# A change to a kernel

A Trainium2 kernel in Tile. Each change is traced through the code before it is run; then its result is given, and at the end why.

## The inputs

From the reference program:

~~~python
D_MODEL = 2048
BATCH = 1
SEQ = 256
DEPTH = 1
N_BRANCH = 4
BRANCH_W = D_MODEL // 4
FOX_HEADS = 8
FOX_HD = BRANCH_W // FOX_HEADS
Q_BLOCK = 128
CONV_W = BRANCH_W
CONV_K = 31
GLA_HEADS = 4
GLA_DK = BRANCH_W // 2
GLA_DV = BRANCH_W
GLA_HK = GLA_DK // GLA_HEADS
GLA_HV = GLA_DV // GLA_HEADS
GLA_RANK = 16
GLA_TEMP = 16.0
GLA_CHUNK = 16
POOL_GROUPS = 4
POOL_GW = BRANCH_W // POOL_GROUPS
POOL_WINDOWS = (2, 4, 8, 16)
D_FF = 5632
FFN_K = 3
EPS = 1e-6
IN_SIZES = (BRANCH_W, BRANCH_W, BRANCH_W, FOX_HEADS,
            2 * CONV_W,
            GLA_DK, GLA_DK, GLA_DV, GLA_RANK, GLA_DV,
            BRANCH_W,
            N_BRANCH * D_MODEL)
D_IN = sum(IN_SIZES)
kernel_name = "hybrid_fox_conformer_gla_pool_block"
_first_inputs = setup_inputs
_narrow_inputs = setup_inputs
~~~

The reference program's inputs, by name, type and shape:

~~~text
x: float32 [1, 256, 2048]
norm1_g: float32 [1, 2048]
w_in: float32 [1, 2048, 12824]
fox_fb: float32 [1, 8]
fox_qg: float32 [1, 64]
fox_kg: float32 [1, 64]
conv_dw: float32 [1, 31, 512]
conv_db: float32 [1, 512]
conv_ln_g: float32 [1, 512]
conv_ln_b: float32 [1, 512]
gla_wa: float32 [1, 16, 256]
gla_ba: float32 [1, 256]
gla_og: float32 [1, 512]
pool_w: float32 [1, 4, 128, 128]
pool_scale: float32 [1, 512]
gate_b: float32 [1, 8192]
w_branch: float32 [1, 4, 512, 2048]
w_out: float32 [1, 2048, 2048]
norm2_g: float32 [1, 2048]
ffn_up: float32 [1, 2048, 11264]
ffn_dw: float32 [1, 3, 11264]
ffn_db: float32 [1, 11264]
ffn_down: float32 [1, 5632, 2048]
~~~

## The kernel

This version passes the check below.

~~~python
from contextlib import ExitStack
import numpy as np
import concourse.bass as bass
import concourse.tile as tile
from concourse import mybir
from concourse._compat import with_exitstack
F32 = mybir.dt.float32
F32R = mybir.dt.float32r
U8 = mybir.dt.uint8
AF = mybir.ActivationFunctionType
ALU = mybir.AluOpType
AX = mybir.AxisListType
PSUM = bass.MemoryType.PSUM
P = 128
S = 256
NT = 2
D = 2048
KT = D // P
BW = 512
NB = 4
DFF = 5632
NPAIR = DFF // BW
FH, FD = 8, 64
GH = 4
CK = 31
EPS = 1e-6
C_FOX, W_FOX = 0, 1544
C_CZ = 1544
C_GQ, C_GK = 2568, 2824
C_GV, W_GLA = 3080, 1040
C_PZ = 4120
C_GT = 4632
LEVELS = (64, 32, 16, 8, 4, 2, 1)
NEG = -1e30
LOAD = 4 * BW
WR = 3
DOWN = (3, 3, 2, 3)
WINDOWS = (2, 4, 8, 16)
K_ID = 0
K_T = 128
K_TLO = K_T + 7 * 128
K_TUP = K_TLO + 128
K_M = K_TUP + 128
K_CB = K_M + 7 * 128
K_RC = K_CB + 256
K_SEL = K_RC + 64
K_MS = K_SEL + 1024
K_ALL = K_MS + 2
PAD = 32
V_N2 = 0
V_PS = V_N2 + 16
V_OG = V_PS + 4
V_LG = V_OG + 4
V_LB = V_LG + 4
V_CB = V_LB + 4
V_QG = V_CB + 4
V_KG = V_QG + 1
V_CW = V_KG + 1
V_FW = V_CW + 4 * CK
V_FB = V_FW + 3 * 88
V_ALL = V_FB + 88
VEC = dict(n2=V_N2, ps=V_PS, og=V_OG, lg=V_LG, lb=V_LB, cb=V_CB, qg=V_QG, kg=V_KG, cw=V_CW, fw=V_FW, fb=V_FB)
def shape_constants():
    c = np.zeros((P, K_ALL), np.float32)
    u = np.arange(P)[:, None]
    t = np.arange(P)[None, :]
    c[:, K_ID : K_ID + P] = u == t
    for i, h in enumerate(LEVELS):
        same = u // h == t // h
        up = (t // h) % 2 == 1
        c[:, K_T + i * P : K_T + (i + 1) * P] = same & np.where(up, u <= t, u > t)
        c[:, K_M + i * P : K_M + (i + 1) * P] = (u // (2 * h) == t // (2 * h)) & ((u // h) % 2 == 0) & up
    c[:, K_TLO : K_TLO + P] = u > t
    c[:, K_TUP : K_TUP + P] = u <= t
    c[:, K_CB + P : K_CB + 2 * P] = np.where(t <= u, 0.0, NEG)
    for g, w in enumerate(WINDOWS):
        c[:, K_RC + 16 * g : K_RC + 16 * (g + 1)] = 1.0 / np.minimum(np.arange(16) + 1, w)
    for h in range(FH):
        for r in (h, FH + h):
            r += 64 * (h % 2)
            c[r, K_SEL + h * P : K_SEL + (h + 1) * P] = 1.0
    for b in (0, 64):
        c[b : b + 8, K_MS + 1] = 1.0
        c[b + 8 : b + 16, K_MS] = 1.0
        c[b + 8 : b + 16, K_MS + 1] = -1.0
    return c
@with_exitstack
def layer(ctx, tc, a):
    nc = tc.nc
    V, A, T = nc.vector, nc.scalar, nc.tensor
    w_in = a["w_in"][0]
    w_out = a["w_out"][0]
    w_branch = a["w_branch"][0]
    ffn_up = a["ffn_up"][0]
    ffn_down = a["ffn_down"][0]
    cst = ctx.enter_context(tc.tile_pool(name="cst", bufs=1))
    ident = cst.tile([P, P], F32, name="ident")
    ones = cst.tile([P, P], F32, name="ones")
    warm = cst.tile([P, 1], F32, name="warm")
    vecT = cst.tile([P, V_ALL], F32, name="vecT")
    rstd = cst.tile([P, NT], F32, name="rstd")
    tri = cst.tile([P, P], F32, name="tri")
    rc = cst.tile([P, 64], F32, name="rc")
    cst.tile([P, PAD // 4], F32, name="pad")
    wp = ctx.enter_context(tc.tile_pool(name="wp", bufs=3))
    ap_ = ctx.enter_context(tc.tile_pool(name="act", bufs=4))
    accp = ctx.enter_context(tc.tile_pool(name="accp", bufs=4, space=PSUM))
    tpp = ctx.enter_context(tc.tile_pool(name="tpp", bufs=2, space=PSUM))
    mxp = ctx.enter_context(tc.tile_pool(name="mxp", bufs=2, space=PSUM))
    V.memset(ones, 1.0)
    A.activation(warm, ones[:, 0:1], AF.Sqrt)
    pw_ = mxp.tile([P, 512], F32, name="mx")
    for _ in range(12):
        T.matmul(pw_[:, :P], ones, ones, start=True, stop=True)
    bg = []
    credit = [0.0]
    def pump(ns):
        credit[0] += ns
        while bg and credit[0] > 0:
            try:
                credit[0] -= next(bg[0])
            except StopIteration:
                bg.pop(0)
        if not bg:
            credit[0] = 0.0
    later = []
    def step(ns):
        if later:
            f = later.pop(0)
            if f is not None:
                f()
        else:
            pump(ns)
    def flush():
        while later:
            step(0)
    def drain():
        while bg:
            for _ in bg[0]:
                pass
            bg.pop(0)
        credit[0] = 0.0
    def wtile(name, dt, ks, n, size, bufs=None):
        w = wp.tile([P, size], dt, name=name, bufs=bufs)
        return w[:, : ks * BW].rearrange("p (j n) -> p j n", j=ks)[:, :, :n]
    def units(src, c0, n, sizes, loads):
        k0 = have = 0
        loads = list(loads)
        for ks in sizes:
            if k0 == have:
                m = loads.pop(0)
                raw = wtile("wr", F32, m, n, LOAD, WR)
                nc.sync.dma_start(
                    out=raw,
                    in_=src[k0 * P : (k0 + m) * P, c0 : c0 + n].rearrange("(j p) n -> p j n", p=P),
                )
                base, have = k0, k0 + m
            part = raw[:, k0 - base : k0 - base + ks]
            hi = wtile("wh", F32R, ks, n, 2 * BW)
            A.copy(out=hi, in_=part)
            lo = wtile("wl", F32R, ks, n, 2 * BW)
            V.tensor_tensor(out=lo, in0=part, in1=hi.bitcast(F32), op=ALU.subtract)
            yield k0, hi, lo
            k0 += ks
    def product(src, c0, n, stat, sizes=None, loads=None, tail=False):
        nk = len(stat)
        acc = [accp.tile([P, 512], F32, name="acc") for _ in range(NT)]
        for k0, hi, lo in units(src, c0, n, sizes or [2] * (nk // 2), loads or [4] * (nk // 4)):
            ks = hi.shape[1]
            for ts in ((0,), (1,)) if tail and k0 + ks == nk else ((0, 1),):
                for j in range(ks):
                    xh, xl = stat[k0 + j]
                    for t in ts:
                        s = slice(t * P, (t + 1) * P)
                        o = acc[t][:, :n]
                        T.matmul(o, xh[:, s], hi[:, j], start=(k0 + j == 0), stop=False)
                        T.matmul(o, xl[:, s], hi[:, j], start=False, stop=False)
                for j in range(ks):
                    xh, _ = stat[k0 + j]
                    for t in ts:
                        s = slice(t * P, (t + 1) * P)
                        T.matmul(
                            acc[t][:, :n], xh[:, s], lo[:, j], start=False, stop=(k0 + j == nk - 1)
                        )
            step(1200.0)
        return acc
    def rsqrt(pool, ssq, n, scale, tag):
        v = pool.tile([P, n], F32, name=tag + "v", tag=tag + "v")
        V.tensor_scalar(v, ssq, scale, EPS, ALU.mult, ALU.add)
        r = pool.tile([P, n], F32, name=tag + "r", tag=tag + "r")
        A.activation(r, v, AF.Sqrt)
        V.reciprocal(out=r, in_=r)
        e = pool.tile([P, n], F32, name=tag + "e", tag=tag + "e")
        V.tensor_tensor(out=e, in0=v, in1=r, op=ALU.mult)
        V.tensor_tensor(out=e, in0=e, in1=r, op=ALU.mult)
        V.tensor_scalar(e, e, -0.5, 1.5, ALU.mult, ALU.add)
        V.tensor_tensor(out=r, in0=r, in1=e, op=ALU.mult)
        return r
    def split_out(hi, lo, src, scale=None):
        if scale is None:
            A.copy(out=hi, in_=src)
            V.tensor_tensor(out=lo, in0=src, in1=hi.bitcast(F32), op=ALU.subtract)
        else:
            A.activation(hi, src, AF.Identity, scale=scale)
            V.scalar_tensor_tensor(
                out=lo, in0=src, scalar=scale, in1=hi.bitcast(F32), op0=ALU.mult, op1=ALU.subtract
            )
    def act_tiles():
        return (
            ap_.tile([P, 4, S], F32R, name="ah", tag="ah"),
            ap_.tile([P, 4, S], F32R, name="al", tag="al"),
        )
    def transposed(get, scales=None, tiles=None):
        hi, lo = tiles or act_tiles()
        for b in range(2):
            pt = tpp.tile([P, 2, S], F32, name="pt")
            for i in range(2):
                for t in range(NT):
                    T.transpose(pt[:, i, t * P : (t + 1) * P], get(t, 2 * b + i), ident)
            if scales is None:
                split_out(hi[:, 2 * b : 2 * b + 2], lo[:, 2 * b : 2 * b + 2], pt)
            else:
                for i in range(2):
                    split_out(hi[:, 2 * b + i], lo[:, 2 * b + i], pt[:, i], scales[2 * b + i])
        return hi, lo
    def stationary(pairs):
        return [(hi[:, j], lo[:, j]) for hi, lo in pairs for j in range(4)]
    with ExitStack() as ph1:
        op_ = ph1.enter_context(tc.tile_pool(name="op", bufs=2))
        p1 = ph1.enter_context(tc.tile_pool(name="p1", bufs=1))
        gp = ph1.enter_context(tc.tile_pool(name="gp", bufs=5))
        y = p1.tile([P, NT, D], F32, name="y")
        n1g = p1.tile([P, 16], F32, name="n1g")
        A.dma_start(out=n1g, in_=a["n1T"])
        hT = [act_tiles() for _ in range(4)]
        hS = stationary(hT)
        xts = [gp.tile([P, 4, S], F32, name="gt") for _ in range(4)]
        sqs = p1.tile([P, 4, S], F32, name="sqs")
        def load_x(*halves):
            for c in halves:
                nc.sync.dma_start(
                    out=xts[c // 2][:, 2 * (c % 2) : 2 * (c % 2) + 2],
                    in_=a["xT"][:, 2 * c * S : (2 * c + 2) * S].rearrange("p (c t) -> p c t", t=S),
                )
        def make_h(*blocks):
            for c in blocks:
                q, i = c // 4, c % 4
                split_out(hT[q][0][:, i], hT[q][1][:, i], xts[q][:, i], n1g[:, c : c + 1])
        def make_ssq(q):
            if q == 0:
                A.activation(sqs, xts[q], AF.Square)
            else:
                sq = gp.tile([P, 4, S], F32, name="gt")
                A.activation(sq, xts[q], AF.Square)
                V.tensor_tensor(out=sqs, in0=sqs, in1=sq, op=ALU.add)
        def make_rstd():
            sx = p1.tile([P, S], F32, name="sqx")
            V.tensor_reduce(out=sx, in_=sqs.rearrange("p c t -> p t c"), axis=AX.X, op=ALU.add)
            ps = mxp.tile([P, 512], F32, name="mx")
            for t in range(NT):
                T.matmul(ps[:, t : t + 1], sx[:, t * P : (t + 1) * P], ones[:, 0:1], start=True, stop=True)
            V.tensor_copy(out=rstd, in_=rsqrt(p1, ps[:, 0:NT], NT, 1.0 / D, "x"))
        def vec(name, i=0):
            return vecT[:, VEC[name] + i : VEC[name] + i + 1]
        def o_tiles():
            return (
                op_.tile([P, 4, S], F32R, name="oh", tag="oh"),
                op_.tile([P, 4, S], F32R, name="ol", tag="ol"),
            )
        def z_scaled(dst, acc, n=BW):
            for t in range(NT):
                A.activation(dst[:, t], acc[t][:, :n], AF.Identity, scale=rstd[:, t : t + 1])
        def z_tok(dst, c0, w, n):
            for b0 in range(0, w, n):
                m = min(n, w - b0)
                z_scaled(dst[:, :, b0 : b0 + m], product(w_in, c0 + b0, m, hS), m)
        def transposed_to(outs, src):
            def half(b):
                pt = tpp.tile([P, 2, S], F32, name="pt")
                for i in range(2):
                    for t in range(NT):
                        c = 2 * b + i
                        T.transpose(
                            pt[:, i, t * P : (t + 1) * P], src[:, t, c * P : (c + 1) * P], ident
                        )
                outs[b](pt)
            later.extend([None, lambda: half(0), lambda: half(1)])
        def gates(n):
            out = []
            for d in range(4):
                bias = gp.tile([P, BW], F32, name="gb", tag="gb", bufs=3)
                col = n * D + d * BW
                nc.sync.dma_start(
                    out=bias, in_=a["gate_b"][0:1, col : col + BW].partition_broadcast(P)
                )
                acc = product(w_in, C_GT + col, BW, hS)
                g = gp.tile([P, NT, BW], F32, name="gt")
                for t in range(NT):
                    V.scalar_tensor_tensor(
                        out=g[:, t], in0=acc[t], scalar=rstd[:, t : t + 1], in1=bias,
                        op0=ALU.mult, op1=ALU.add,
                    )
                A.activation(g, g, AF.Sigmoid)
                out.append(g)
            return out
        def branch(n, g, oT, first=False, done=None):
            st = stationary([oT])
            for d in range(4):
                acc = product(w_branch[n], d * BW, BW, st)
                for t in range(NT):
                    yd = y[:, t, d * BW : (d + 1) * BW]
                    if first:
                        V.tensor_tensor(out=yd, in0=acc[t], in1=g[d][:, t], op=ALU.mult)
                    else:
                        V.tensor_tensor(out=g[d][:, t], in0=acc[t], in1=g[d][:, t], op=ALU.mult)
                        V.tensor_tensor(out=yd, in0=yd, in1=g[d][:, t], op=ALU.add)
                if done is not None:
                    done(d)
        def bcast(ap, dim, n):
            ap = ap.unsqueeze(dim)
            shape = list(ap.shape)
            shape[dim] = n
            return ap.to_broadcast(shape)
        def pool_branch(pp, pw, sA, oT):
            s0, s1 = sA
            sm = pp.tile([P, 4, S], F32, name="pmix")
            for g in range(4):
                src, dst = (s0, s1)
                for i in range(g + 1):
                    sh = 1 << i
                    V.tensor_tensor(
                        out=dst[:, 16:], in0=src[:, g, 16:] if i == 0 else src[:, 16:],
                        in1=src[:, g, 16 - sh : 16 + S - sh] if i == 0 else src[:, 16 - sh : 16 + S - sh],
                        op=ALU.add,
                    )
                    src, dst = dst, (s1 if dst is not s1 else pool_tmp)
                    yield 340
                V.tensor_tensor(
                    out=sm[:, g, 0:16], in0=src[:, 16:32], in1=rc[:, 16 * g : 16 * g + 16], op=ALU.mult
                )
                V.tensor_tensor(
                    out=sm[:, g, 0:16], in0=sm[:, g, 0:16], in1=s0[:, g, 16:32], op=ALU.subtract
                )
                V.scalar_tensor_tensor(
                    out=sm[:, g, 16:], in0=src[:, 32:], scalar=1.0 / WINDOWS[g], in1=s0[:, g, 32:],
                    op0=ALU.mult, op1=ALU.subtract,
                )
                yield 600
            yield 2600
            for g in range(4):
                pm = mxp.tile([P, 512], F32, name="mx")
                T.matmul(pm[:, :S], pw[:, g], sm[:, g], start=True, stop=True)
                split_out(oT[0][:, g], oT[1][:, g], pm[:, :S], vec("ps", g))
                yield 1300
        def conv_branch(pp, up, oT):
            acc = pp.tile([P, 4, S], F32, name="cacc")
            for j in range(CK):
                for c in range(4):
                    if j == 0:
                        V.tensor_scalar(
                            acc[:, c], up[:, c, 0:S], vec("cw", c), vec("cb", c), ALU.mult, ALU.add
                        )
                    else:
                        V.scalar_tensor_tensor(
                            out=acc[:, c], in0=up[:, c, j : j + S], scalar=vec("cw", 4 * j + c),
                            in1=acc[:, c], op0=ALU.mult, op1=ALU.add,
                        )
                    yield 340
            nrm = pp.tile([P, NT, BW], F32, name="cnrm")
            for t in range(NT):
                pt = mxp.tile([P, 512], F32, name="mx")
                for c in range(4):
                    T.transpose(pt[:, c * P : (c + 1) * P], acc[:, c, t * P : (t + 1) * P], ident)
                st = pp.tile([P, 6], F32, name="cst6", bufs=2)
                V.bn_stats(out=st, in_=pt)
                mv = pp.tile([P, 2], F32, name="cmv", bufs=2)
                V.bn_aggr(out=mv, in_=st)
                r = rsqrt(pp, mv[:, 1:2], 1, 1.0, f"cv{t}")
                V.tensor_scalar(nrm[:, t], pt, mv[:, 0:1], r, ALU.subtract, ALU.mult)
                yield 2000
            for b in range(2):
                pt = mxp.tile([P, 512], F32, name="mx")
                ov = pp.tile([P, 2, S], F32, name="cov", bufs=2)
                for i in range(2):
                    c = 2 * b + i
                    for t in range(NT):
                        T.transpose(
                            pt[:, i * S + t * P : i * S + (t + 1) * P],
                            nrm[:, t, c * P : (c + 1) * P], ident,
                        )
                    A.activation(
                        ov[:, i], pt[:, i * S : (i + 1) * S], AF.Silu, bias=vec("lb", c), scale=vec("lg", c)
                    )
                split_out(oT[0][:, 2 * b : 2 * b + 2], oT[1][:, 2 * b : 2 * b + 2], ov)
                yield 700
        def logsig(pp, src, n, tag):
            e = pp.tile([P, n], F32, name=tag + "e")
            A.activation(e, src, AF.Abs)
            A.activation(e, e, AF.Exp, scale=-1.0)
            A.activation(e, e, AF.Ln, bias=1.0)
            return e
        def gla_branch(pp, zc, gqT, gkT, tms, msk, wab, oT):
            aug = pp.tile([32, S], F32, name="aug")
            V.memset(aug, 1.0)
            pa = mxp.tile([P, 512], F32, name="mx")
            for t in range(NT):
                T.transpose(pa[:16, t * P : (t + 1) * P], zc[:, t, 512:528], ident)
            V.tensor_copy(out=aug[0:16], in_=pa[:16, :S])
            lh = pp.tile([P, NT, 256], F32R, name="lh")
            ll = pp.tile([P, NT, 256], F32R, name="ll")
            pl = mxp.tile([P, 512], F32, name="mx")
            for t in range(NT):
                T.matmul(
                    pl[:, t * 256 : (t + 1) * 256], aug[0:17, t * P : (t + 1) * P], wab[0:17],
                    start=True, stop=True,
                )
            e = logsig(pp, pl, 512, "gl")
            la = pp.tile([P, 512], F32, name="la")
            V.tensor_scalar(la, pl, 0.0, 1.0 / 16.0, ALU.min, ALU.mult)
            V.scalar_tensor_tensor(
                out=la, in0=e, scalar=-1.0 / 16.0, in1=la, op0=ALU.mult, op1=ALU.add
            )
            split_out(lh.rearrange("p t d -> p (t d)"), ll.rearrange("p t d -> p (t d)"), la)
            yield 5200
            sr = pp.tile([P, NT, BW], F32, name="sr")
            A.activation(sr, zc[:, :, 528:1040], AF.Sigmoid)
            V.tensor_tensor(out=sr, in0=sr, in1=zc[:, :, 528:1040], op=ALU.mult)
            yield 1100
            go = pp.tile([P, NT, BW], F32, name="go")
            gss = pp.tile([P, NT * GH], F32, name="gss")
            X = pp.tile([P, 2, NT, 8, P], F32, name="gx")
            for dt in range(2):
                ds = slice(dt * P, (dt + 1) * P)
                for t in range(NT):
                    for b in range(2):
                        px = mxp.tile([P, 512], F32, name="mx")
                        if b == 0:
                            parts = ((px, tms[:, 0:512]),)
                        else:
                            parts = (
                                (px[:, 0:384], tms[:, 512:896]),
                                (px[:, 384:512], tms[:, 896 + t * P : 896 + (t + 1) * P]),
                            )
                        for o, m in parts:
                            T.matmul(o, lh[:, t, ds], m, start=True, stop=False)
                            T.matmul(o, ll[:, t, ds], m, start=False, stop=True)
                        A.activation(
                            X[:, dt, t, 4 * b : 4 * b + 4].rearrange("p l s -> p (l s)"), px, AF.Exp
                        )
                        yield 700
            for li, h in enumerate(LEVELS):
                xv = X[:, :, :, li].rearrange("p d t (b u h) -> p (d t) b u h", u=2, h=h)
                for u_, src in ((1, gqT), (0, gkT)):
                    sv = src.rearrange("p d (t b u h) -> p (d t) b u h", t=NT, u=2, h=h)
                    V.tensor_tensor(
                        out=xv[:, :, :, u_], in0=xv[:, :, :, u_], in1=sv[:, :, :, u_], op=ALU.mult
                    )
                yield 700
            for t, src in ((0, gkT), (1, gqT)):
                V.tensor_tensor(
                    out=X[:, :, t, 7], in0=X[:, :, t, 7], in1=src[:, :, t * P : (t + 1) * P], op=ALU.mult
                )
            yield 700
            at = pp.tile([P, 2, 4, P], F32, name="at")
            ao = pp.tile([P, 2, 2, P], F32, name="ao")
            for li in (7, 0, 1, 2, 3, 4, 5, 6):
                pss = [mxp.tile([P, 512], F32, name="mx") for _ in range(2)]
                for dt in range(2):
                    for t in range(NT):
                        for h in range(2):
                            hs = slice(h * 64, (h + 1) * 64)
                            q = 2 * dt + t
                            if li == 7:
                                l_, r_ = (x[hs, dt, t * P : (t + 1) * P] for x in (gkT, gqT))
                            else:
                                l_ = r_ = X[hs, dt, t, li]
                            T.matmul(pss[h][:, q * P : (q + 1) * P], l_, r_, start=True, stop=True)
                for h in range(2):
                    pv_ = pss[h].rearrange("p (q s) -> p q s", q=4)
                    if li == 7:
                        V.tensor_tensor(out=at[:, h], in0=pv_, in1=bcast(ident, 1, 4), op=ALU.mult)
                    else:
                        V.copy_predicated(at[:, h], bcast(msk[:, li * P : (li + 1) * P], 1, 4), pv_)
                yield 1300
            for h in range(2):
                hs = slice(h * 64, (h + 1) * 64)
                ps = mxp.tile([P, 512], F32, name="mx")
                for dt in range(2):
                    T.matmul(
                        ps[:, dt * P : (dt + 1) * P], X[hs, dt, 0, 7], X[hs, dt, 1, 7], start=True, stop=True
                    )
                A.copy(out=ao[:, h], in_=ps[:, :256].rearrange("p (d s) -> p d s", d=2))
            for dt in range(2):
                po = mxp.tile([P, 512], F32, name="mx")
                for t in range(NT):
                    for h in range(2):
                        c = (2 * dt + h) * P
                        o = po[:, (2 * t + h) * P : (2 * t + h + 1) * P]
                        if t == 1:
                            T.matmul(o, ao[:, h, dt], zc[:, 0, c : c + P], start=True, stop=False)
                        T.matmul(o, at[:, h, 2 * dt + t], zc[:, t, c : c + P], start=(t == 0), stop=True)
                for t in range(NT):
                    for h in range(2):
                        q = GH * t + 2 * dt + h
                        A.activation(
                            go[:, t, (2 * dt + h) * P : (2 * dt + h + 1) * P],
                            po[:, (2 * t + h) * P : (2 * t + h + 1) * P],
                            AF.Square, accum_out=gss[:, q : q + 1],
                        )
                A.copy(
                    out=go[:, :, dt * 256 : (dt + 1) * 256], in_=po.rearrange("p (t c) -> p t c", t=NT)
                )
                yield 100
            r = rsqrt(pp, gss, NT * GH, 1.0 / P, "gr")
            for t in range(NT):
                gv = go[:, t].rearrange("p (h d) -> p h d", h=GH)
                V.tensor_tensor(
                    out=gv, in0=gv, in1=bcast(r[:, t * GH : (t + 1) * GH], 2, P), op=ALU.mult
                )
            V.tensor_tensor(out=go, in0=go, in1=sr, op=ALU.mult)
            yield 3000
            yield from o_transposed(go, oT, [vec("og", c) for c in range(4)])
        def o_transposed(src, oT, scales=None):
            for b in range(2):
                pt = mxp.tile([P, 512], F32, name="mx")
                for i in range(2):
                    for t in range(NT):
                        c = 2 * b + i
                        T.transpose(
                            pt[:, i * S + t * P : i * S + (t + 1) * P],
                            src[:, t, c * P : (c + 1) * P], ident,
                        )
                if scales is None:
                    split_out(
                        oT[0][:, 2 * b : 2 * b + 2], oT[1][:, 2 * b : 2 * b + 2],
                        pt.rearrange("p (i s) -> p i s", i=2),
                    )
                else:
                    for i in range(2):
                        c = 2 * b + i
                        split_out(oT[0][:, c], oT[1][:, c], pt[:, i * S : (i + 1) * S], scales[c])
                yield 700
        def fox_branch(pp, za, fb, sel, cb, msel, oT):
            rq = pp.tile([P, NT * 16], F32, name="fss")
            for t in range(NT):
                sq = pp.tile([P, 1024], F32, name="fsq")
                A.activation(sq, za[:, t, 0:1024], AF.Square)
                V.tensor_reduce(
                    out=rq[:, t * 16 : (t + 1) * 16], in_=sq.rearrange("p (h d) -> p h d", d=FD),
                    axis=AX.X, op=ALU.add,
                )
                yield 1200
            r = rsqrt(pp, rq, NT * 16, 1.0 / FD, "fr")
            for t in range(NT):
                zv = za[:, t, 0:1024].rearrange("p (h d) -> p h d", d=FD)
                V.tensor_tensor(
                    out=zv, in0=zv, in1=bcast(r[:, t * 16 : (t + 1) * 16], 2, FD), op=ALU.mult
                )
                yield 1200
            qs = pp.tile([P, 1], F32, name="fqs")
            V.tensor_scalar(qs, vec("qg"), vec("kg"), FD**-0.5, ALU.mult, ALU.mult)
            qkT = pp.tile([P, 4, 2, S], F32, name="fqk")
            for pr in range(4):
                pt = mxp.tile([P, 512], F32, name="mx")
                for i in range(2):
                    for t in range(NT):
                        T.transpose(
                            pt[:, i * S + t * P : i * S + (t + 1) * P],
                            za[:, t, i * 512 + pr * P : i * 512 + (pr + 1) * P], ident,
                        )
                A.activation(qkT[:, pr, 0], pt[:, 0:S], AF.Identity, scale=qs)
                V.tensor_copy(out=qkT[:, pr, 1], in_=pt[:, S : 2 * S])
                yield 340
            lf = pp.tile([P, NT, 8], F32, name="flf")
            for t in range(NT):
                V.tensor_tensor(out=lf[:, t], in0=za[:, t, 1536:1544], in1=fb, op=ALU.add)
            lff = lf.rearrange("p t h -> p (t h)")
            e = logsig(pp, lff, 16, "fl")
            V.tensor_scalar(lff, lff, 0.0, None, ALU.min)
            V.tensor_tensor(out=lff, in0=lff, in1=e, op=ALU.subtract)
            nlf = pp.tile([P, NT, P], F32, name="fnl")
            V.memset(nlf, 0.0)
            for i in (0, 8, 64, 72):
                V.tensor_scalar(nlf[:, :, i : i + 8], lf, -1.0, None, ALU.mult)
            yield 900
            pc = mxp.tile([P, 512], F32, name="mx")
            for t in range(NT):
                o = pc[:, 8 * t : 8 * t + 8]
                if t:
                    T.matmul(o, ones, lf[:, 0], start=True, stop=False)
                T.matmul(o, tri, lf[:, t], start=(t == 0), stop=True)
            ct = pp.tile([P, NT * 8], F32, name="fct")
            V.tensor_copy(out=ct, in_=pc[:, 0:16])
            pn = mxp.tile([P, 512], F32, name="mx")
            for t in range(NT):
                o = pn[:, t * P : (t + 1) * P]
                if t:
                    T.matmul(o, nlf[:, 0], ones, start=True, stop=False)
                T.matmul(o, nlf[:, t], tri, start=(t == 0), stop=True)
            ch = pp.tile([P, S], F32R, name="fch")
            V.tensor_copy(out=ch, in_=pn[:, :S])
            cm = pp.tile([P, S], F32, name="fcm")
            V.tensor_scalar(cm, ch.bitcast(F32), msel[:, 1:2], None, ALU.mult)
            cr = pp.tile([P, S], F32R, name="fcr")
            V.scalar_tensor_tensor(
                out=cr, in0=pn[:, :S], scalar=msel[:, 0:1], in1=cm, op0=ALU.mult, op1=ALU.add
            )
            yield 1200
            fo = pp.tile([P, NT, BW], F32, name="fo")
            for t in range(NT):
                w = P * (t + 1)
                nh = 4 // (t + 1)
                scs = [pp.tile([P, 4, S], F32, name="fsc", bufs=2) for _ in range(2)]
                for h2 in range(t + 1):
                    pss = [mxp.tile([P, 512], F32, name="mx") for _ in range(2)]
                    for i in range(nh):
                        hl = h2 * nh + i
                        for step_ in range(2):
                            for hf in range(2):
                                h = 2 * hl + hf
                                hs = slice(hf * 64, hf * 64 + 64)
                                o = pss[hf][:, i * w : (i + 1) * w]
                                if step_ == 0:
                                    T.matmul(
                                        o, qkT[hs, hl, 0, t * P : (t + 1) * P], qkT[hs, hl, 1, 0:w],
                                        start=True, stop=False,
                                    )
                                else:
                                    T.matmul(o, sel[hs, h], cr[hs, 0:w], start=False, stop=True)
                    for hf in range(2):
                        for i in range(nh):
                            hl = h2 * nh + i
                            h = 2 * hl + hf
                            V.scalar_tensor_tensor(
                                out=scs[hf][:, hl, :w], in0=pss[hf][:, i * w : (i + 1) * w],
                                scalar=ct[:, 8 * t + h : 8 * t + h + 1],
                                in1=cb[:, S - w :], op0=ALU.add, op1=ALU.add,
                            )
                    yield 1700
                for hf in range(2):
                    sc = scs[hf]
                    mx = pp.tile([P, 4], F32, name="fmx", bufs=2)
                    V.tensor_reduce(out=mx, in_=sc[:, :, :w], axis=AX.X, op=ALU.max)
                    V.tensor_scalar(mx, mx, -1.0, None, ALU.mult)
                    sm = pp.tile([P, 4], F32, name="fsm", bufs=2)
                    for hl in range(4):
                        A.activation(
                            sc[:, hl, :w], sc[:, hl, :w], AF.Exp, bias=mx[:, hl : hl + 1],
                            accum_out=sm[:, hl : hl + 1],
                        )
                    V.reciprocal(out=sm, in_=sm)
                    yield 700 * (t + 1)
                    pT = pp.tile([P, NT, 4, P], F32, name="fpT", bufs=2)
                    for s_ in range(t + 1):
                        pt = mxp.tile([P, 512], F32, name="mx")
                        for hl in range(4):
                            T.transpose(
                                pt[:, hl * P : (hl + 1) * P], sc[:, hl, s_ * P : (s_ + 1) * P], ident
                            )
                        A.copy(out=pT[:, s_].rearrange("p h t -> p (h t)"), in_=pt)
                    po = mxp.tile([P, 512], F32, name="mx")
                    for hl in range(4):
                        h = 2 * hl + hf
                        for s_ in range(t + 1):
                            T.matmul(
                                po[:, hl * FD : (hl + 1) * FD], pT[:, s_, hl],
                                za[:, s_, 1024 + h * FD : 1024 + (h + 1) * FD],
                                start=(s_ == 0), stop=(s_ == t),
                            )
                    V.tensor_tensor(
                        out=fo[:, t].rearrange("p (h u d) -> p h u d", u=2, d=FD)[:, :, hf],
                        in0=po[:, 0:256].rearrange("p (h d) -> p h d", d=FD),
                        in1=bcast(sm, 2, FD), op=ALU.mult,
                    )
                    yield 400
            yield from o_transposed(fo, oT)
        with tc.tile_pool(name="pDB", bufs=1) as pp:
            up = pp.tile([P, 4, CK - 1 + S], F32, name="up")
            V.memset(up[:, :, 0 : CK - 1], 0.0)
            load_x(0)
            make_h(0, 1)
            later += [
                lambda: (load_x(1), make_h(2, 3)),
                lambda: load_x(2, 3),
                lambda: (make_h(4, 5, 6, 7), load_x(4, 5)),
                None,
                lambda: (make_h(8, 9, 10, 11), load_x(6, 7)),
                None,
                lambda: make_h(12, 13, 14, 15),
            ]
            acc = product(w_in, C_CZ + BW, BW, hS, sizes=(1, 1) + (2,) * 7, loads=(1, 1, 2, 4, 4, 4))
            flush()
            A.dma_start(out=ident, in_=a["consts"][:, K_ID : K_ID + P])
            A.dma_start(out=vecT, in_=a["vecs"])
            A.dma_start(out=tri, in_=a["consts"][:, K_TUP : K_TUP + P])
            A.dma_start(out=rc, in_=a["consts"][:, K_RC : K_RC + 64])
            sg = gp.tile([P, NT, BW], F32, name="gt")
            def gate_evac():
                for t in range(NT):
                    A.activation(sg[:, t], acc[t], AF.Sigmoid, scale=rstd[:, t : t + 1])
            later += [lambda q=q: make_ssq(q) for q in range(4)] + [make_rstd, gate_evac]
            acca = product(w_in, C_CZ, BW, hS)
            for t in range(NT):
                V.scalar_tensor_tensor(
                    out=sg[:, t], in0=acca[t], scalar=rstd[:, t : t + 1], in1=sg[:, t],
                    op0=ALU.mult, op1=ALU.mult,
                )
            transposed_to(
                [lambda pt, b=b: A.copy(out=up[:, 2 * b : 2 * b + 2, CK - 1 :], in_=pt) for b in range(2)], sg
            )
            oB = o_tiles()
            later.append(lambda: bg.append(conv_branch(pp, up, oB)))
            pw = pp.tile([P, 4, P], F32, name="pw")
            A.dma_start(out=pw, in_=a["pool_w"][0].rearrange("g c d -> c g d"))
            s0 = pp.tile([P, 4, 16 + S], F32, name="s0")
            V.memset(s0[:, :, 0:16], 0.0)
            s1 = pp.tile([P, 16 + S], F32, name="s1")
            V.memset(s1[:, 0:16], 0.0)
            pool_tmp = pp.tile([P, 16 + S], F32, name="s2")
            V.memset(pool_tmp[:, 0:16], 0.0)
            zd = gp.tile([P, NT, BW], F32, name="gt")
            z_tok(zd, C_PZ, BW, BW)
            transposed_to(
                [lambda pt, b=b: A.copy(out=s0[:, 2 * b : 2 * b + 2, 16:], in_=pt) for b in range(2)], zd
            )
            oD = o_tiles()
            later.append(lambda: bg.insert(0, pool_branch(pp, pw, (s0, s1), oD)))
            g = gates(3)
            branch(3, g, oD, first=True)
            drain()
        with tc.tile_pool(name="pC", bufs=1) as pp:
            stg = pp.tile([P, 2, NT, 8, P], F32, name="gx").rearrange("p d t l s -> p (d t l s)")[:, : 16 * P]
            A.dma_start(out=stg, in_=a["consts"][:, K_T : K_T + 16 * P])
            tms = pp.tile([P, 9 * P], F32R, name="tms")
            A.copy(out=tms, in_=stg[:, : 9 * P])
            msk = pp.tile([P, 7 * P], U8, name="msk")
            A.copy(out=msk, in_=stg[:, 9 * P :])
            wab = pp.tile([32, 256], F32, name="wab")
            A.dma_start(out=wab[0:16], in_=a["gla_wa"][0])
            A.dma_start(out=wab[16:17], in_=a["gla_ba"])
            gqT = pp.tile([P, 2, S], F32, name="gqT")
            gkT = pp.tile([P, 2, S], F32, name="gkT")
            zc = pp.tile([P, NT, W_GLA], F32, name="zc")
            zq = gp.tile([P, NT, BW], F32, name="gt")
            z_tok(zq, C_GQ, BW, BW)
            transposed_to(
                [
                    lambda pt: A.activation(gqT, pt, AF.Copy, scale=64**-0.5),
                    lambda pt: A.copy(out=gkT, in_=pt),
                ],
                zq,
            )
            z_tok(zc, C_GV, W_GLA, 348)
            oC = o_tiles()
            bg.append(gla_branch(pp, zc, gqT, gkT, tms, msk, wab, oC))
            g = gates(1)
            branch(1, g, oB)
            drain()
        with tc.tile_pool(name="pA", bufs=1) as pp:
            za = pp.tile([P, NT, W_FOX], F32, name="za")
            fb = pp.tile([P, 8], F32, name="fb")
            A.dma_start(out=fb, in_=a["fox_fb"].partition_broadcast(P))
            cb = pp.tile([P, S], F32, name="cb")
            A.dma_start(out=cb, in_=a["consts"][:, K_CB : K_CB + S])
            sst = pp.tile([P, 1024], F32, name="sst")
            A.dma_start(out=sst, in_=a["consts"][:, K_SEL : K_SEL + 1024])
            sel = pp.tile([P, 8, P], F32R, name="sel")
            A.copy(out=sel.rearrange("p h t -> p (h t)"), in_=sst)
            msel = pp.tile([P, 2], F32, name="msel")
            A.dma_start(out=msel, in_=a["consts"][:, K_MS : K_MS + 2])
            z_tok(za, C_FOX, W_FOX, 386)
            oA = o_tiles()
            bg.append(fox_branch(pp, za, fb, sel, cb, msel, oA))
            g = gates(2)
            branch(2, g, oC)
            g = gates(0)
            drain()
            yT = []
            branch(
                0, g, oA,
                done=lambda d: yT.append(
                    transposed(lambda t, i: y[:, t, (4 * d + i) * P : (4 * d + i + 1) * P])
                ),
            )
    hp = ctx.enter_context(tc.tile_pool(name="hp", bufs=4))
    p2 = ctx.enter_context(tc.tile_pool(name="p2", bufs=1))
    x2 = p2.tile([P, NT, D], F32, name="x2")
    nc.sync.dma_start(out=x2, in_=a["x"][0].rearrange("(t p) d -> p t d", p=P))
    yS = stationary(yT)
    h2S = []
    ss2 = p2.tile([P, NT, 4], F32, name="ss2")
    for d in range(4):
        acc = product(w_out, d * BW, BW, yS)
        for t in range(NT):
            xd = x2[:, t, d * BW : (d + 1) * BW]
            V.tensor_tensor(out=xd, in0=acc[t], in1=xd, op=ALU.add)
        hi = hp.tile([P, 4, S], F32R, name="h2h", tag="h2h")
        lo = hp.tile([P, 4, S], F32R, name="h2l", tag="h2l")
        for b in range(2):
            pt = tpp.tile([P, 2, S], F32, name="pt")
            for i in range(2):
                c = 4 * d + 2 * b + i
                for t in range(NT):
                    T.transpose(pt[:, i, t * P : (t + 1) * P], x2[:, t, c * P : (c + 1) * P], ident)
            for i in range(2):
                c = 4 * d + 2 * b + i
                split_out(hi[:, 2 * b + i], lo[:, 2 * b + i], pt[:, i], vec("n2", c))
        h2S += stationary([(hi, lo)])
        for t in range(NT):
            sq = p2.tile([P, BW], F32, name="sq2", bufs=2)
            A.activation(
                sq, x2[:, t, d * BW : (d + 1) * BW], AF.Square, accum_out=ss2[:, t, d : d + 1]
            )
    s2 = p2.tile([P, NT], F32, name="s2s")
    V.tensor_reduce(out=s2, in_=ss2, axis=AX.X, op=ALU.add)
    rstd2 = rsqrt(p2, s2, NT, 1.0 / D, "x2")
    up_ = ctx.enter_context(tc.tile_pool(name="fu", bufs=2))
    def half(pair, is_v, u):
        acc = product(ffn_up, (NPAIR if is_v else 0) * BW + pair * BW, BW, h2S)
        pu = up_.tile([P, NT, BW], F32, name="pu")
        for t in range(NT):
            A.activation(pu[:, t], acc[t], AF.Identity, scale=rstd2[:, t : t + 1])
        def conv(b):
            pt = tpp.tile([P, 2, S], F32, name="pt")
            for i in range(2):
                c = 2 * b + i
                for t in range(NT):
                    T.transpose(pt[:, i, t * P : (t + 1) * P], pu[:, t, c * P : (c + 1) * P], ident)
            for i in range(2):
                c = 2 * b + i
                ch = (NPAIR if is_v else 0) * 4 + pair * 4 + c
                A.activation(
                    u[:, c], pt[:, i], AF.Identity, bias=vec("fb", ch), scale=vec("fw", 2 * 88 + ch)
                )
                for sh, tap in ((1, 1), (2, 0)):
                    V.scalar_tensor_tensor(
                        out=u[:, c, sh:], in0=pt[:, i, : S - sh], scalar=vec("fw", tap * 88 + ch),
                        in1=u[:, c, sh:], op0=ALU.mult, op1=ALU.add,
                    )
                if not is_v:
                    A.activation(u[:, c], u[:, c], AF.Silu)
        later.extend([lambda: conv(0), lambda: conv(1)])
    def pair_up(pair):
        ua = up_.tile([P, 4, S], F32, name="ua")
        uv = up_.tile([P, 4, S], F32, name="uv")
        hi, lo = act_tiles()
        half(pair, False, ua)
        half(pair, True, uv)
        def glu():
            V.tensor_tensor(out=uv, in0=ua, in1=uv, op=ALU.mult)
            split_out(hi, lo, uv)
        later.append(glu)
        return hi, lo
    out = a["out"][0].rearrange("(t p) d -> p t d", p=P)
    def down(pairs, tiles, last):
        st = stationary(tiles)
        w = ffn_down[pairs[0] * BW : (pairs[-1] + 1) * BW]
        for d in range(4):
            ds = slice(d * BW, (d + 1) * BW)
            acc = product(w, d * BW, BW, st, tail=last and d == 3)
            for t in range(NT):
                V.tensor_tensor(out=x2[:, t, ds], in0=acc[t], in1=x2[:, t, ds], op=ALU.add)
                if last:
                    nc.sync.dma_start(out=out[:, t, ds], in_=x2[:, t, ds])
    pending = None
    p0 = 0
    for size in DOWN:
        pairs = list(range(p0, p0 + size))
        p0 += size
        tiles = []
        for i, pr in enumerate(pairs):
            tiles.append(pair_up(pr))
            if i == 0 and pending is not None:
                down(*pending, False)
        pending = (pairs, tiles)
    down(*pending, True)
def feature_columns(inputs):
    cols = [inputs[n][0].reshape(-1, P) for n in ("norm2_g", "pool_scale", "gla_og", "conv_ln_g", "conv_ln_b", "conv_db")]
    cols += [np.tile(inputs[n][0], 2)[None] for n in ("fox_qg", "fox_kg")]
    cols += [inputs[n][0].reshape(-1, P) for n in ("conv_dw", "ffn_dw", "ffn_db")]
    return np.ascontiguousarray(np.concatenate(cols, axis=0).T)
_INS = [
    "x", "norm1_g", "w_in", "fox_fb", "fox_qg", "fox_kg", "conv_dw", "conv_db", "conv_ln_g", "conv_ln_b",
    "gla_wa", "gla_ba", "gla_og", "pool_w", "pool_scale", "gate_b", "w_branch", "w_out", "norm2_g",
    "ffn_up", "ffn_dw", "ffn_db", "ffn_down",
]
def kernel(**inputs):
    import concourse.bacc as bacc
    from concourse.bass_utils import run_bass_kernel_spmd
    nc = bacc.Bacc("TRN2", target_bir_lowering=False, num_devices=1)
    given = {n: np.ascontiguousarray(inputs[n]) for n in _INS}
    given["consts"] = shape_constants()
    given["xT"] = np.ascontiguousarray(inputs["x"][0].T.reshape(KT, P, S).transpose(1, 0, 2).reshape(P, KT * S))
    given["n1T"] = np.ascontiguousarray(inputs["norm1_g"][0].reshape(KT, P).T)
    given["vecs"] = feature_columns(inputs)
    arrays, args = {}, {}
    for n, v in given.items():
        arrays[f"in_{n}"] = v
        args[n] = nc.dram_tensor(f"in_{n}", v.shape, mybir.dt.from_np(v.dtype), kind="ExternalInput").ap()
    args["out"] = nc.dram_tensor("out", (1, S, D), F32, kind="ExternalOutput").ap()
    with tile.TileContext(nc) as tc:
        layer(tc, args)
    r = run_bass_kernel_spmd(nc, [arrays], core_ids=[0])
    return r.results[0]["out"]
~~~

## The check

Each version is built for the chip and then run in the instruction-level simulator with its race detector on. The run must end, and the outputs must be finite and agree with the reference within bounds. A version can fail by a data race, a semaphore race, a deadlock, NaN or inf, wrong values, a read of memory that it has not written, or a refusal by the build. The simulator fills memory that was never written with NaN and refuses most reads of bytes that still belong to an earlier tile. Tile gives a tile its slot at its first write; tiles of one tag take their slots in the order in which the code first writes them, while other ready work may be reordered; a deadlock over slots is found when the kernel is built.

## Change 1, to the kernel above

~~~diff
--- before.py
+++ after.py
@@ -46,7 +46,7 @@
 K_SEL = K_RC + 64
 K_MS = K_SEL + 1024
 K_ALL = K_MS + 2
-PAD = 32
+PAD = 1440
 V_N2 = 0
 V_PS = V_N2 + 16
 V_OG = V_PS + 4
@@ -56,10 +56,8 @@
 V_QG = V_CB + 4
 V_KG = V_QG + 1
 V_CW = V_KG + 1
-V_FW = V_CW + 4 * CK
-V_FB = V_FW + 3 * 88
-V_ALL = V_FB + 88
-VEC = dict(n2=V_N2, ps=V_PS, og=V_OG, lg=V_LG, lb=V_LB, cb=V_CB, qg=V_QG, kg=V_KG, cw=V_CW, fw=V_FW, fb=V_FB)
+V_ALL = V_CW + 4 * CK
+VEC = dict(n2=V_N2, ps=V_PS, og=V_OG, lg=V_LG, lb=V_LB, cb=V_CB, qg=V_QG, kg=V_KG, cw=V_CW)
 def shape_constants():
     c = np.zeros((P, K_ALL), np.float32)
     u = np.arange(P)[:, None]
@@ -815,42 +813,52 @@
     V.tensor_reduce(out=s2, in_=ss2, axis=AX.X, op=ALU.add)
     rstd2 = rsqrt(p2, s2, NT, 1.0 / D, "x2")
     up_ = ctx.enter_context(tc.tile_pool(name="fu", bufs=2))
+    shifted = []
+    for i in range(2):
+        zs = []
+        for sh in (1, 2):
+            zt = p2.tile([P, NT, BW], F32, name=f"z{sh}{i}")
+            V.memset(zt[0:sh, 0, :], 0.0)
+            zs.append(zt)
+        shifted.append(zs)
     def half(pair, is_v, u):
-        acc = product(ffn_up, (NPAIR if is_v else 0) * BW + pair * BW, BW, h2S)
+        n = (NPAIR if is_v else 0) + pair
+        acc = product(ffn_up, n * BW, BW, h2S)
+        taps = up_.tile([P, 4, BW], F32, name="taps")
+        nc.sync.dma_start(
+            out=taps.rearrange("p k c -> p (k c)"), in_=a["taps"][n : n + 1, :].partition_broadcast(P)
+        )
         pu = up_.tile([P, NT, BW], F32, name="pu")
         for t in range(NT):
             A.activation(pu[:, t], acc[t], AF.Identity, scale=rstd2[:, t : t + 1])
-        def conv(b):
-            pt = tpp.tile([P, 2, S], F32, name="pt")
-            for i in range(2):
-                c = 2 * b + i
-                for t in range(NT):
-                    T.transpose(pt[:, i, t * P : (t + 1) * P], pu[:, t, c * P : (c + 1) * P], ident)
-            for i in range(2):
-                c = 2 * b + i
-                ch = (NPAIR if is_v else 0) * 4 + pair * 4 + c
-                A.activation(
-                    u[:, c], pt[:, i], AF.Identity, bias=vec("fb", ch), scale=vec("fw", 2 * 88 + ch)
-                )
-                for sh, tap in ((1, 1), (2, 0)):
-                    V.scalar_tensor_tensor(
-                        out=u[:, c, sh:], in0=pt[:, i, : S - sh], scalar=vec("fw", tap * 88 + ch),
-                        in1=u[:, c, sh:], op0=ALU.mult, op1=ALU.add,
-                    )
-                if not is_v:
-                    A.activation(u[:, c], u[:, c], AF.Silu)
-        later.extend([lambda: conv(0), lambda: conv(1)])
+        zs = shifted[is_v]
+        for sh, zt in zip((1, 2), zs):
+            nc.gpsimd.dma_start(
+                out=zt[sh:P].rearrange("p t c -> p (t c)"), in_=pu[0 : P - sh].rearrange("p t c -> p (t c)")
+            )
+            nc.gpsimd.dma_start(out=zt[0:sh, 1, :], in_=pu[P - sh : P, 0, :])
+        def tap(k):
+            return taps[:, k].unsqueeze(1).to_broadcast([P, NT, BW])
+        def conv(k):
+            if k == 2:
+                V.tensor_tensor(out=u, in0=pu, in1=tap(2), op=ALU.mult)
+                V.tensor_tensor(out=u, in0=u, in1=tap(3), op=ALU.add)
+            else:
+                zt = zs[1 - k]
+                V.tensor_tensor(out=zt, in0=zt, in1=tap(k), op=ALU.mult)
+                V.tensor_tensor(out=u, in0=u, in1=zt, op=ALU.add)
+                if k == 0 and not is_v:
+                    A.activation(u, u, AF.Silu)
+        later.extend([None, lambda: conv(2), lambda: conv(1), lambda: conv(0)])
     def pair_up(pair):
-        ua = up_.tile([P, 4, S], F32, name="ua")
-        uv = up_.tile([P, 4, S], F32, name="uv")
-        hi, lo = act_tiles()
+        ua = up_.tile([P, NT, BW], F32, name="ua")
+        uv = up_.tile([P, NT, BW], F32, name="uv")
+        tiles = act_tiles()
         half(pair, False, ua)
         half(pair, True, uv)
-        def glu():
-            V.tensor_tensor(out=uv, in0=ua, in1=uv, op=ALU.mult)
-            split_out(hi, lo, uv)
-        later.append(glu)
-        return hi, lo
+        later.append(lambda: V.tensor_tensor(out=uv, in0=ua, in1=uv, op=ALU.mult))
+        later.append(lambda: transposed(lambda t, i: uv[:, t, i * P : (i + 1) * P], tiles=tiles))
+        return tiles
     out = a["out"][0].rearrange("(t p) d -> p t d", p=P)
     def down(pairs, tiles, last):
         st = stationary(tiles)
@@ -877,7 +885,7 @@
 def feature_columns(inputs):
     cols = [inputs[n][0].reshape(-1, P) for n in ("norm2_g", "pool_scale", "gla_og", "conv_ln_g", "conv_ln_b", "conv_db")]
     cols += [np.tile(inputs[n][0], 2)[None] for n in ("fox_qg", "fox_kg")]
-    cols += [inputs[n][0].reshape(-1, P) for n in ("conv_dw", "ffn_dw", "ffn_db")]
+    cols += [inputs[n][0].reshape(-1, P) for n in ("conv_dw",)]
     return np.ascontiguousarray(np.concatenate(cols, axis=0).T)
 _INS = [
     "x", "norm1_g", "w_in", "fox_fb", "fox_qg", "fox_kg", "conv_dw", "conv_db", "conv_ln_g", "conv_ln_b",
@@ -893,6 +901,10 @@
     given["xT"] = np.ascontiguousarray(inputs["x"][0].T.reshape(KT, P, S).transpose(1, 0, 2).reshape(P, KT * S))
     given["n1T"] = np.ascontiguousarray(inputs["norm1_g"][0].reshape(KT, P).T)
     given["vecs"] = feature_columns(inputs)
+    given["taps"] = np.ascontiguousarray(
+        np.concatenate([inputs["ffn_dw"][0], inputs["ffn_db"]], axis=0)
+        .reshape(4, 2 * NPAIR, BW).transpose(1, 0, 2).reshape(2 * NPAIR, 4 * BW)
+    )
     arrays, args = {}, {}
     for n, v in given.items():
         arrays[f"in_{n}"] = v
~~~

### Trace

1. Hunks in order.
 - `PAD = 1440`: the unused `pad` tile in `cst` grows.
 - `V_ALL = V_CW + 4 * CK`: `vecT` loses the `fw` and `fb` columns, and `VEC` loses those names.
 - Four new tiles `z10, z20, z11, z21` in `p2`, each [P, 2, 512], with row memsets.
 - `half`: new tag `taps` in `fu`, four gpsimd DMAs' worth of shift work per pair (two per shifted tile), convolution in token layout, and four entries pushed on `later`.
 - `pair_up`: `ua`/`uv` become [P, NT, BW], two closing entries go on `later`, and `transposed(..., tiles=tiles)` now writes `ah`/`al`.
 - `feature_columns` drops two inputs, and the host adds `given["taps"]`.

2. Constants space. Before, `vecT` had 514 columns, which is 2056 bytes, plus 32 of pad, giving 2088. Now 162 columns are 648 bytes, plus 1440, giving 2088. Rounding each tile up to 32 bytes gives 2112 on both sides. Phase 1 therefore keeps its total.

3. Phase 2 space. `cst` is about 3968 bytes, `wp` 3*8192 + 3*4096 + 3*4096 = 49152, `act` 32768, `hp` 32768. `p2` is x2 16384, sq2 4096, four z tiles 16384 and about 160 of small tiles. `fu` is 2*(8192 + 3*4096) = 40960. The sum is 196640 bytes, against roughly 208 KiB (212992) usable according to the SBUF page of the Trainium skill. It fits with about 16 KB left.

4. Vector columns. `feature_columns` gives 16 + 5*4 + 2 + 124 = 162 rows before the transpose, matching `V_ALL` = 38 + 124. Are `vec("fw", ...)` or `vec("fb", ...)` still called? Both calls stood only in the removed `conv(b)`. `vec("n2", c)`, `ps`, `og`, `lg`, `lb`, `cb`, `qg`, `kg` and `cw` keep their offsets.

5. Taps. `ffn_dw[0]` is (3, 11264) and `ffn_db` is (1, 11264). Stacked they are (4, 11264), reshaped to (4, 22, 512), and transposed to row n = four taps of 512 channels. `n = (NPAIR if is_v else 0) + pair` runs from 0 to 21. Slot 3 is the bias, added by `tap(3)`. The array is put in `given` before the loop that creates the DRAM tensors. Indexing is right.

6. Shifted tiles. For sh = 1: `zt[1:128]` takes `pu[0:127]` for both t, and `zt[0:1, 1]` takes `pu[127:128, 0]`. Token t*128+p therefore receives token t*128+p-1, including across the block boundary. Row 0 of t = 0 was set to 0.0. For sh = 2 the rows are 0:2 and 126:128. Does the in-place product `zt = zt * tap(k)` spoil the zero rows for later pairs? Zero times a finite tap stays zero, and no DMA writes `zt[0:sh, 0]`. `zs[1 - k]` gives shift 1 for k = 1 and shift 2 for k = 0, matching taps 1 and 0. The arithmetic is sound.

7. Reuse of the z tiles, one set per `is_v`. Are a half's entries issued before the next writing of its set? The a-half pushes 4, and the v-half's product makes 8 steps (16 K tiles, two each), so all four pop. The v-half's 4 plus 2 closing entries, 6 in all, pop within the 8 steps of the next a-half or earlier in a `down`. So the old multiplies precede the new DMAs in program order, and the shared tiles then give Tile its dependencies.

8. Operands. `tensor_tensor` with SBUF inputs all starting at partition 0 is legal, and the same-quadrant condition on the Vector page is met. The gpsimd DMAs are SBUF to SBUF and same dtype. No PSUM operand goes to gpsimd. The transposes read `uv[:, t, i*P:(i+1)*P]` of [P, NT, BW], in range.

9. When are the `ah`/`al` tiles of a pair written, against when `down` reads them? The first three groups: `down(*pending, False)` comes after `pair_up` of the next group's first pair. That call's a-half product makes 8 steps and pops all 6 leftover entries of the preceding pair. So at the first `down`, pairs 0, 1, 2 are written. The entries of pair 3 that are left are not used by that `down`. This closes for groups 0, 1 and 2.

10. The last group: DOWN = (3, 3, 2, 3), so pairs 8, 9, 10, and `down(*pending, True)` directly follows `pair_up(10)`. No `flush()` stands between. `later` then holds six entries: None, conv(2), conv(1), conv(0), the product `ua * uv`, and the `transposed`. `stationary(tiles)` has 12 entries, so `product` uses sizes [2]*6 and takes k0 = 0, 2, 4, 6, 8, 10 with one `step(1200.0)` after each unit's matmuls.
 - After k0 = 0: None. After 2: conv(2). After 4: conv(1). After 6: conv(0).
 - k0 = 8 reads `stat[8]` and `stat[9]`, which are `hi[:, 0]`, `hi[:, 1]` and the `lo` parts of pair 10's tiles.
 - After k0 = 8: the multiply. k0 = 10 reads `stat[10]`, `stat[11]`. After k0 = 10: `transposed`, the first and only write of that pair.

 So for d = 0, the matmuls at k0 = 8 and 10 are issued before any instruction writes their stationary tiles.

11. Did the old code have the same gap? It left three entries: conv(0), conv(1), glu. They popped after k0 = 0, 2 and 4, so the tiles were written before k0 = 8. The new queue is three longer, which is one unit too late for k0 = 10 and two for k0 = 8.

12. Could Tile repair this? It derives dependencies from the traced order of accesses. A read traced before the write becomes a write-after-read, not a wait for the data. The tile has no slot contents of its own at that point, since a slot comes with the first write; its bytes are unwritten or belong to an earlier `ah` tile. For d = 1 to 3 the tile is written and those reads are fine.

13. Forecast. The arithmetic, space and reuse close. The one certain fault, on every schedule, is the read of pair 10's `ah`/`al` at k0 = 8 in the last `down`, d = 0, before the `transposed` entry is popped. It should be reported as a read of memory not written or still another tile's. A refusal or slot cycle at build is the second possibility, since the read precedes the tile's first write.

Verdict before the run: it reads memory that it has not written, or goes out of bounds (chance of passing: 3 in 100).

### Result

The version read memory that it had not written, or went out of bounds.

~~~text
RuntimeError: Attempt to read data for sbuf tensor ah_10629 (id: 1537) accessed memory that's potentially conflicting with
  - ah_8613 (line 208, id: 1245)
~~~

## Trying a fix

Step 10 found this. `ah_10629` (id 1537) is likely pair 10's `ah`, read at k0 = 8 before the sixth leftover entry writes it. `ah_8613` (line 208, id 1245) is an earlier tile of that tag, whose bytes step 12 allowed for.

~~~diff
--- before.py
+++ after.py
@@ -882,4 +882,5 @@
                 down(*pending, False)
         pending = (pairs, tiles)
+    flush()
     down(*pending, True)
 def feature_columns(inputs):
~~~

`flush()` pops all six entries, so `transposed` writes pair 10's tiles before the last `down` traces any read. Earlier groups already pop theirs within 8 steps. No tile or byte is added; at most four `ah`/`al` pairs are live, and the slot taken by pair 10 was last read by an earlier `down`. The remaining risk is a second fault in the shifted tiles or `taps`, hidden until now because the run stopped; their arithmetic and dependencies recount cleanly. Chance of passing: 90 in 100.

The patched version passed the check.

The pass confirms the order: six entries are now issued before the last `down`. It also clears, in the simulator, the forecast's doubt about `taps` and the shifted tiles; the patched version was not run on a chip. The patch cures the fault and keeps the token layout. In the code's order it gives up the interleaving of pair 10's leftover work with the final `down`'s matmuls; Tile may still reorder work that is ready.

## Why change 1 failed

The code's order decides the case: a read traced before the write of its data gets no dependency on that write, so the last producer's entries have to pop before the first unit that reads them. The removed code left three entries, popped after the units at k0 = 0, 2 and 4, and that protected the same `down`. A chip would be harmed too, by the code's order: stale values would enter the first 512 output columns (not run).

The trace in hindsight. The forecast and its cause were right. Steps 10 and 11 decided it, by running the six-entry queue against the six units and comparing it with the old three. Recounted, the constants come to 2088 bytes on both sides, the vectors to 162 rows, the second phase to 196640 bytes, and the taps to 22 rows; all hold.

Step 1 is false in "four gpsimd DMAs' worth of shift work per pair": `half` issues four and a pair runs it twice, so eight. It did not bear on the verdict.

The result settles the doubt left in step 13 between a build refusal or slot cycle and a simulator read error: the read error came. The pass of the patched version agrees with steps 5 to 8, which found the taps, the shifts, the reuse and the operands sound. No step rested on left-out lines.

To carry over. When a change lengthens a queue of deferred work, count its pops against the first consumer of the last item, especially where the final consumer follows the last producer with no `flush()` and no other product between.
